# A change to a kernel

A Trainium2 kernel in raw Bass. Each change is traced through the code before it is run; then its result is given, and at the end why.

## The inputs

From the reference program:

~~~python
D_MODEL = 1024
BATCH = 1
SEQ = 256
DEPTH = 2
N_RET_HEADS = 4
RET_HEAD_DIM = 128
RET_WIDTH = N_RET_HEADS * RET_HEAD_DIM
POOL_WINDOWS = (2, 4, 8, 16)
POOL_GROUP_DIM = 128
POOL_WIDTH = len(POOL_WINDOWS) * POOL_GROUP_DIM
MIX_WIDTH = RET_WIDTH + POOL_WIDTH
IN_WIDTH = 4 * RET_WIDTH + POOL_WIDTH
CHUNK = 128
ROPE_BASE = 10000.0
CONV_WIDTH = 31
D_FF = -(-8 * D_MODEL // (3 * 256)) * 256
EPS = 1e-6
N_EVEN = (DEPTH + 1) // 2
N_ODD = DEPTH // 2
N_MIXERS = 2
CONV_WIDTH_2 = 3
HEAD_DIM = 64
N_Q_HEADS = D_MODEL // HEAD_DIM
N_KV_HEADS = 4
GROUP = N_Q_HEADS // N_KV_HEADS
WINDOW = 128
BLOCK = 128
D_FF_2 = ((8 * D_MODEL // 3 + 255) // 256) * 256
QKV_WIDTH = (N_Q_HEADS + 2 * N_KV_HEADS) * HEAD_DIM
N_CONV_LAYERS = (DEPTH + 1) // 2
N_ATTN_LAYERS = DEPTH // 2
_drawn_inputs = setup_inputs
def setup_inputs(seed=0):
    out = dict(first_inputs(seed))
    for name, value in second_inputs(seed + 1).items():
        if name != "x":
            out[name + "_2"] = value
    return out
def setup_inputs(seed=0):
    import zlib
    import numpy as np
    out = dict(_drawn_inputs(seed))
    spreads = {}
    factors = {'conv_b_pw1': 7.315,
     'conv_b_dw': 3.604,
     'conv_ln_b': 7.818,
     'conv_b_pw2': 4.713,
     'attn_q_gain_2': 5.508,
     'attn_k_gain_2': 7.588,
     'attn_sinks_2': 74.83}
    for name, (base, spread) in spreads.items():
        noise = np.random.default_rng([zlib.crc32(name.encode()), seed]).standard_normal(out[name].shape)
        drawn = base * np.exp(spread * noise) if base else spread * noise
        out[name] = __import__('jax').numpy.asarray(drawn.astype(out[name].dtype))
    for name, factor in factors.items():
        out[name] = (out[name] * factor).astype(out[name].dtype)
    return out
~~~

## The kernel

This version passes the check below. Parts that the changes do not touch are left out, as marked.

~~~python
from contextlib import ExitStack
import numpy as np
import concourse.bass as bass
from concourse import mybir
F32 = mybir.dt.float32
F32R = mybir.dt.float32r
I32 = mybir.dt.int32
ALU = mybir.AluOpType
ACT = mybir.ActivationFunctionType
AX = mybir.AxisListType
P = 128
D = 1024
T = 256
KD = D // P
FF = 2816
KF = FF // P
EPS = 1e-6
PIECE = 1024
CHUNK = 2 * PIECE
RAW = 3
RING = 6
SCR = 12032
TAPS = 12
DIAGS = 24
COLS = {}
# ... lines 26 to 29 left out
    COLS[_name] = _at
    _at += _n
NCOL = _at
C_ID, C_DEC, C_NEG, C_COR, C_INV, C_SGN = 0, 128, 128 + 1024, 1536, 1600, 1601
NCONST = 1602
QG, KG, SK, NROW = 0, 64, 128, 144
# ... lines 36 to 41 left out
HALF_PI = float(np.float32(np.pi / 2))
PI_IN = 3.1415925
class Queue:
    def __init__(self, sem):
        self.sem, self.n, self.items, self.seen = sem, 0, [], {}
    def wait(self, *toks):
        for sem, val in toks:
            if self.seen.get(id(sem), 0) < val:
                self.seen[id(sem)] = val
                self.items.append(lambda e, s=sem, v=val: e.wait_ge(s, v))
    def op(self, fn, *toks):
        self.wait(*toks)
        self.n += 1
        self.items.append(lambda e: fn(e).then_inc(self.sem, 1))
        return (self.sem, self.n)
    def raw(self, fn, *toks):
        self.wait(*toks)
        self.items.append(lambda e: fn(e))
# ... lines 60 to 63 left out
    def __init__(self, aps):
        self.aps, self.free, self.i = aps, [[] for _ in aps], -1
# ... lines 66 to 69 left out
def stretch(ap, axis, n):
    shape = list(ap.shape)
    shape.insert(axis, n)
    return ap.unsqueeze(axis).broadcast_to(shape)
def model_kernel(nc, w, poolw, xT, pos, cols, rows, consts, out):
    ctx = ExitStack()
    with ctx:
        def sb(name, shape, dt=F32):
            return ctx.enter_context(nc.sbuf_tensor(name, shape, dt))
        def sem(name):
            return ctx.enter_context(nc.semaphore(name))
        raw_t = sb("raw_t", [P, RAW, CHUNK])
        hi_t = sb("hi_t", [P, RING, PIECE], F32R)
        lo_t = sb("lo_t", [P, RING, PIECE], F32R)
        h = sb("h", [P, KD, T])
        xh = sb("xh", [P, KD, T], F32R)
        xl = sb("xl", [P, KD, T], F32R)
        fh = sb("fh", [P, KF, T], F32R)
        fl = sb("fl", [P, KF, T], F32R)
        cst = sb("cst", [P, NCONST])
        col = sb("col", [P, NCOL])
        row = sb("row", [P, NROW])
        pw = sb("pw", [P, 4, P])
        one = sb("one", [P, P])
        mh = sb("mh", [P, 32])
        rbc = sb("rbc", [P, T])
# ... lines 96 to 103 stand in the diff
        pe = Queue(sem("s_pe"))
        dve = Queue(sem("s_dve"))
        act = Queue(sem("s_act"))
# ... lines 107 to 122 stand in the diff
        pw_in = load(act, "pw", pw[:, :, :], poolw)
        n_pieces = w.shape[0] * 2
        hi_tok, lo_tok, freed = {}, {}, {}
        def load_chunk(c):
            if c >= w.shape[0]:
                return
            if c >= RAW:
# ... lines 130 to 165 stand in the diff
            b = idle.pop(0)
            pe.wait(*bank_free[b])
            return b, banks[:, b, :]
        def free_bank(b, *toks):
            bank_free[b] = list(toks)
            idle.append(b)
        def mm(out_, l, r_, start, stop, inc=False, toks=(), skip=False):
            fn = lambda e: e.matmul(out_, l, r_, start=start, stop=stop, skip_group_check=skip)
            if inc:
                return pe.op(fn, *toks)
            pe.raw(fn, *toks)
        def mm3(out_, wt, a_hi, a_lo, toks, first, last, stationary_w, end=None, skip=False):
# ... lines 178 to 188 left out
        def product(nk, units, a_hi, a_lo, a_tok, evac, hooks=None):
            hooks = hooks or {}
            late = []
            ready = not hooks
            for u, n in enumerate(units):
# ... lines 194 to 199 stand in the diff
                late.append((u, b, ps, tok))
                if u in hooks:
                    ready = hooks[u]() or ready
                if ready:
                    for item in late:
                        evac(*item)
                    late = []
            assert not late
        ones_tok = dve.op(lambda e: e.memset(one[:, :], 1.0))
        mh_tok = pool.op(lambda e: e.memset(mh[:, :], -0.5))
# ... lines 210 to 233 stand in the diff
                         toks=(ss["t"], ones_tok))
            ss["read"] = [tok]
            a = dve.op(lambda e: e.tensor_scalar(st[:, 0, :], ps[:, 0:2], 1.0 / D, EPS, ALU.mult, ALU.add), tok)
            free_bank(b, a)
            c = pool.op(lambda e: e.tensor_tensor(st[:, 1, :], st[:, 0, :], mh[:, 0:2], ALU.pow), a, mh_tok,
                        *rs["st"])
            rs["st"] = []
            rs["pow"] = c
            for i in range(2 if diagonals else 0):
                rs["dg"] = dve.op(lambda e, i=i: e.tensor_scalar(dg[:, i, :], ident, st[:, 1, i:i + 1], None, ALU.mult),
                                  c, cst_in)
        def rms_b(square=False):
            b, ps = bank()
            tok = mm(ps[:, 0:T], one[:, :], dg[:, :, :].rearrange("p a b -> p (a b)"), True, True, inc=True,
                     toks=(rs["dg"],))
            rs["t"] = dve.op(lambda e: e.tensor_copy(rbc[:, :], ps[:, 0:T]), tok, *rs["used"])
            free_bank(b, rs["t"])
# ... lines 251 to 256 stand in the diff
                if extra:
                    extra()
                return True
            return {1: rms_a, 2: last}
# ... lines 261 to 266 stand in the diff
                                                 ALU.subtract), a)
# ... lines 268 to 274 stand in the diff
            def up(u, b, ps, tok):
                i, t, free = t_ring.next()
                j, s, sfree = s_ring.next()
                l, m, mfree = m_ring.next()
                tv = t.rearrange("p (a b) -> p a b", a=2)
                a = dve.op(lambda e: e.tensor_tensor(tv, ps.rearrange("p (a b) -> p a b", a=2),
                                                     stretch(rbc[:, :], 1, 2), ALU.mult), tok, rs["t"], *free)
# ... lines 282 to 304 stand in the diff
                return mm3(ps, wt, fh[:, k, :], fl[:, k, :], f_tok[k], n == 0 and j % 2 == 0, n == KD - 1, True,
                           skip=True)
            def outer(self, blocks=8):
                for _ in range(blocks):
                    self.block(self.at, self.done)
                    self.at += 1
                    if self.at == 8:
# ... lines 312 to 333 stand in the diff
            cosr, sinr = scratch(4 * T, T), scratch(5 * T, T)
            qk = scratch(6 * T, 8 * T).rearrange("p (a b) -> p a b", a=8)
            vt = scratch(14 * T, 4 * T).rearrange("p (a b) -> p a b", a=2)
            gs = scratch(18 * T, 4 * T).rearrange("p (a b) -> p a b", a=4)
            UP = 16 + T
            up = scratch(22 * T, 4 * UP).rearrange("p (a b) -> p a b", a=4)
# ... lines 340 to 463 left out
            for half in range(2):
                b, ps = bank()
                for i in range(2):
                    gi = 2 * half + i
                    tok = mm(ps[:, i * T:(i + 1) * T], pw[:, gi, :], y_ap[gi], True, True, inc=True,
                             toks=(pw_in, y_tok[gi]))
                for i in range(2):
                    gi = 2 * half + i
                    a = act.op(lambda e, gi=gi, i=i, ps=ps: e.activation(
                        fh[:, 4 + gi, :], ps[:, i * T:(i + 1) * T], ACT.Copy, scale=colv("pool_s", gi)), tok, col_in)
                for i in range(2):
                    gi = 2 * half + i
                    c = dve.op(lambda e, gi=gi, i=i, ps=ps: e.scalar_tensor_tensor(
                        fl[:, 4 + gi, :], ps[:, i * T:(i + 1) * T], colv("pool_s", gi),
# ... lines 478 to 484 stand in the diff
                b, ps = bank()
                tok = mm(ps, one[:, :], oT[:, 2 * pr:2 * pr + 2, :], True, True, inc=True, toks=(o_tok[pr],))
                a = dve.op(lambda e, pr=pr, ps=ps: e.scalar_tensor_tensor(
                    oT[:, 2 * pr:2 * pr + 2, :], two(ps), -1.0 / P, oT[:, 2 * pr:2 * pr + 2, :], ALU.mult, ALU.add),
                    tok)
# ... lines 490 to 523 left out
        def conformer():
            UP = 32 + T
# ... lines 526 to 583 left out
            def taps():
                u, l, ub, d, diags = todo.pop(0)
                b, ps = bank()
                for n, (i, dgk, k, x) in enumerate(diags):
                    tok = mm(ps[:, 0:T], dgk, ub[:, 2 + k:2 + k + T], n == 0, n == TAPS - 1, inc=True, toks=(x, d))
                    dgr.free[i] = [tok]
                u_r.free[l].append(tok)
                dw_tok[u] = dve.op(lambda e: e.tensor_tensor(dw[:, u, :], ps[:, 0:T], dw[:, u, :], ALU.add), tok,
                                   sums[u])
                free_bank(b, dw_tok[u])
# ... lines 594 to 612 left out
            for i in range(2):
                for j in range(8):
                    tok = mm(ps[:, i:i + 1], dsq[:, j, i * P:(i + 1) * P], one[:, 0:1], j == 0, j == 7,
                             inc=(j == 7), toks=(q_tok[j // 2],))
            a = dve.op(lambda e, ps=ps: e.tensor_scalar(st[:, 0, :], ps[:, 0:2], 1.0 / D, EPS, ALU.mult, ALU.add), tok)
            free_bank(b, a)
            c = pool.op(lambda e: e.tensor_tensor(st[:, 1, :], st[:, 0, :], mh[:, 0:2], ALU.pow), a)
            for i in range(2):
                d = dve.op(lambda e, i=i: e.tensor_scalar(dg[:, i, :], ident, st[:, 1, i:i + 1], None, ALU.mult), c)
# ... lines 622 to 628 stand in the diff
                    q_tok[i])
                for j in (2 * i, 2 * i + 1):
                    s = act.op(lambda e, j=j: e.activation(dsq[:, j, :], dw[:, j, :], ACT.Silu,
                                                           scale=colv("ln_g", j), bias=colv("ln_b", j)), a)
                    put_f(j, dsq[:, j, :], (s,))
# ... lines 634 to 640 stand in the diff
            u_r = Slots([scratch(i * UP, UP) for i in range(2)])
            o0 = 2 * UP
            tb = Slots([scratch(o0 + i * T, T) for i in range(2)])
            tc = Slots([scratch(o0 + 2 * T + i * T, T) for i in range(2)])
            y_r = Slots([scratch(o0 + 4 * T + i * T, T) for i in range(2)])
            pads = [pool.op(lambda e, i=i: e.memset(u_r.aps[i][:, 0:8], 0.0), f_tok[KF - 1][1]) for i in range(2)]
            y_of = {}
            def evac(u, b, ps, tok):
                j = u // 2
                if u % 2 == 0:
                    i, t, free = tb.next()
                    l, ub, ufree = u_r.next()
                    m, y, yfree = y_r.next()
                    a = dve.op(lambda e, t=t: e.tensor_tensor(t, ps[:, 0:T], rb2[:, :], ALU.mult), tok, rs["t"], *free)
                    c = dve.op(lambda e, t=t: e.tensor_tensor(ub[:, 8:UP], ps[:, T:2 * T], t, ALU.mult), a, pads[l],
                               *ufree)
                    free_bank(b, c)
# ... lines 658 to 680 stand in the diff
                o[0] += n
                return scr[:, o[0] - n:o[0]]
            qn = take(2 * D).rearrange("p (a b) -> p a b", a=2)
            kv = take(1024).rearrange("p (a b) -> p a b", a=2)
            kd = take(1024).rearrange("p (a b) -> p a b", a=2)
            qT = take(8 * T).rearrange("p (a b) -> p a b", a=8)
# ... lines 687 to 693 stand in the diff
            r2 = take(32)
            start = f_tok[KF - 1][1]
            g8t = dve.op(lambda e: e.tensor_scalar(g8, row[:, QG:QG + 64], 0.125, None, ALU.mult), row_in, start)
            def project(middle=None):
                bs = [bank(), bank()]
# ... lines 699 to 714 left out
            def heads(ap):
                return ap.rearrange("p (a b) -> p a b", b=64)
# ... lines 717 to 760 left out
            def q_scale(c, qb, q_mm):
                toks = []
                for i in range(2):
                    dst = qn[:, i, c * 512:(c + 1) * 512]
# ... lines 765 to 768 left out
            def q_norm(c, i, tok):
                sq_free = (kd_t[i],) if c == 0 else (q_done[0, i],)
                q_done[c, i] = head_norm(heads(qn[:, i, c * 512:(c + 1) * 512]), 8, (tok, *sq_free),
                                         r2[:, 16 * i:16 * i + 16], heads(sqb[i]), g8, g8t)
            q0 = q_scale(0, *project())
            for i in range(2):
                q_norm(0, i, q0[i])
            q1b, q1_mm = project(k_transposes)
            q_transposes(0)
# ... lines 778 to 792 stand in the diff
                        r = slice(64 * odd, 64 * odd + 64)
                        ps = bs[odd][1]
# ... lines 795 to 800 stand in the diff
                    a = dve.op(lambda e, odd=odd, ps=ps, slope=slope: e.scalar_tensor_tensor(s[:, odd, 1:385], negd, slope, ps[:, 0:384],
                                                                ALU.mult, ALU.add), tok, start, *sc_free[p % 2])
                    free_bank(bs[odd][0], a)
                nm, den = small[p % 2][:, 0:4], small[p % 2][:, 4:8]
                m0 = dve.op(lambda e: e.tensor_reduce(nm[:, 0:2], s[:, :, 0:129], AX.X, ALU.max), a, sunk[p],
                            *small_free[p % 2])
                m1 = dve.op(lambda e: e.tensor_reduce(nm[:, 2:4], s[:, :, 129:386], AX.X, ALU.max), a)
                m = dve.op(lambda e: e.tensor_scalar(nm, nm, -1.0, None, ALU.mult), m0, m1)
                for c in range(4):
                    part, odd = c // 2, c % 2
                    span = s[:, odd, 0:129] if part == 0 else s[:, odd, 129:386]
# ... lines 812 to 817 stand in the diff
                for odd in range(2):
# ... lines 819 to 825 stand in the diff
                        a = dve.op(lambda e, dst=dst, ps=ps: e.tensor_copy(dst, ps[:, 0:384]), tok, *pT_free[p % 2])
                    else:
                        a = act.op(lambda e, dst=dst, ps=ps: e.activation(dst, ps[:, 0:384], ACT.Copy), tok, *pT_free[p % 2])
                    free_bank(b, a)
                    toks.append(a)
                sc_free[p % 2] = [tok]
                pTt[p] = toks
            def values(p):
# ... lines 834 to 911 stand in the diff
        @block.sync
        def _(e):
            sp.play(e)
        @block.gpsimd
        def _(e):
            pool.play(e)
        @block.scalar
        def _(e):
            act.play(e)
        @block.vector
        def _(e):
# ... lines 923 to 926 left out
def kernel(**inputs):
# ... lines 928 to 932 left out
    def tiles(w):
        k, n = w.shape
        return w.reshape(k // 128, 128, n // 128, 128).transpose(1, 2, 0, 3)
# ... lines 936 to 940 left out
    def outer(w, order, n):
        t = tiles(w)[:, :, list(order), :]
        return _np.concatenate([flat(t[:, :, 0:n].transpose(0, 2, 1, 3)), flat(t[:, :, n:])], axis=1)
    def mixed(*parts):
        return flat(_np.stack(parts, axis=2))
# ... lines 946 to 948 left out
    pw1 = a["conv_w_pw1"][0]
    gu2 = a["ffn_w_gate_up_2"]
    def ffn(gate, up, down):
        return [mixed(tiles(gate), tiles(up)), flat(tiles(down))]
# ... lines 953 to 962 stand in the diff
    w = _np.concatenate(parts, axis=1)
    w = _np.ascontiguousarray(w.reshape(128, -1, CHUNK).transpose(1, 0, 2))
    def column(v):
        return _np.asarray(v).reshape(-1, 128).T
    cols = _np.ascontiguousarray(_np.concatenate([
# ... lines 968 to 973 left out
    pos = _np.ascontiguousarray(_np.broadcast_to(a["positions"].reshape(1, 256), (128, 256)))
    xT = _np.ascontiguousarray(a["x"][0].T.reshape(8, 128, 256).transpose(1, 0, 2))
# ... lines 976 to 996 left out
    aps = [nc.dram_tensor(n, v.shape, _mybir.dt.from_np(v.dtype), kind="ExternalInput").ap()
# ... lines 998 to 1003 left out
~~~

## The check

Each version is built for the chip and then run in the instruction-level simulator with its race detector on. The run must end, and the outputs must be finite and agree with the reference within bounds. A version can fail by a data race, a semaphore race, a deadlock, NaN or inf, wrong values, a read of memory that it has not written, or a refusal by the build. The simulator fills memory that was never written with NaN and refuses most reads of bytes that still belong to an earlier tile.

## Change 1, to the kernel above

~~~diff
--- before.py
+++ after.py
@@ -96,8 +96,11 @@
         rb2 = sb("rb2", [P, T])
         ssum = sb("ssum", [P, T])
         sq = sb("sq", [P, 2, T])
-        dg = sb("dg", [P, 2, P])
-        st = sb("st", [P, 2, 2])
+        dg4 = sb("dg", [P, 4, P])
+        dg = dg4[:, 0:2, :]
+        st = sb("st", [P, 6, 2])
+        ssum2 = sb("ssum2", [P, T])
+        gg = sb("gg", [P, KD])
         scr = sb("scr", [P, SCR])
         banks = ctx.enter_context(nc.psum_tensor("banks", [P, 8, 512], F32))
         ident = cst[:, C_ID:C_ID + P]
@@ -107,16 +110,20 @@
         pool = Queue(sem("s_pool"))
         sp = Queue(sem("s_sp"))
         s_raw = [sem(f"s_raw{i}") for i in range(RAW)]
-        s_ld = {n: sem("s_ld_" + n) for n in ("x", "cst", "col", "row", "pw", "pos")}
+        s_ld = {n: sem("s_ld_" + n) for n in ("x0", "x1", "cst", "col", "row", "pw", "pos")}
+        s_first = sem("s_first")
         s_out = sem("s_out")
         def colv(name, i):
             return col[:, COLS[name] + i:COLS[name] + i + 1]
         def load(q, name, dst, src):
             q.raw(lambda e: e.dma_start(dst, src).then_inc(s_ld[name], 16))
             return (s_ld[name], 16)
-        x_in = load(sp, "x", h[:, :, :], xT)
+        col_in = load(act, "col", col[:, :], cols)
+        x_in = [load(sp, "x0", h[:, 0:4, :], xT[:, 0:4, :])]
+        sp.raw(lambda e: e.dma_start(raw_t[:, 0, 0:PIECE], w[0, :, 0:PIECE]).then_inc(s_first, 16))
+        x_in.append(load(sp, "x1", h[:, 4:8, :], xT[:, 4:8, :]))
+        sp.raw(lambda e: e.dma_start(raw_t[:, 0, PIECE:CHUNK], w[0, :, PIECE:CHUNK]).then_inc(s_raw[0], 16))
         cst_in = load(act, "cst", cst[:, :], consts)
-        col_in = load(act, "col", col[:, :], cols)
         row_in = load(act, "row", row[:, :], rows)
         posi = scr[:, 0:T].bitcast(I32)
         pos_in = load(act, "pos", posi, pos)
@@ -130,36 +137,52 @@
                 for p in (2 * (c - RAW), 2 * (c - RAW) + 1):
                     sp.wait(hi_tok[p], lo_tok[p])
             sp.raw(lambda e: e.dma_start(raw_t[:, c % RAW, :], w[c]).then_inc(s_raw[c % RAW], 16))
-        def split(p):
-            if p >= n_pieces:
-                return
-            c, r = p // 2, p % RING
-            src = raw_t[:, c % RAW, (p % 2) * PIECE:(p % 2 + 1) * PIECE]
-            arrived = (s_raw[c % RAW], 16 * (c // RAW + 1))
-            slot_free = [freed[p - RING]] if p >= RING else []
-            hi_tok[p] = act.op(lambda e: e.activation(hi_t[:, r, :], src, ACT.Copy), arrived, *slot_free)
-            lo_tok[p] = dve.op(lambda e: e.tensor_tensor(lo_t[:, r, :], src, hi_t[:, r, :].bitcast(F32), ALU.subtract),
-                               arrived, *slot_free, hi_tok[p])
+        def arrived(p):
+            return (s_first, 16) if p == 0 else (s_raw[p // 2 % RAW], 16 * (p // 2 // RAW + 1))
+        def slot_free(p):
+            return [freed[p - RING]] if p >= RING else []
+        def raw_of(p):
+            return raw_t[:, p // 2 % RAW, (p % 2) * PIECE:(p % 2 + 1) * PIECE]
+        def split_hi(p):
+            hi_tok[p] = act.op(lambda e: e.activation(hi_t[:, p % RING, :], raw_of(p), ACT.Copy), arrived(p),
+                               *slot_free(p))
+        def split_lo(p):
+            lo_tok[p] = dve.op(lambda e: e.tensor_tensor(lo_t[:, p % RING, :], raw_of(p),
+                                                         hi_t[:, p % RING, :].bitcast(F32), ALU.subtract),
+                               arrived(p), *slot_free(p), hi_tok[p])
             if p % 2:
-                load_chunk(c + RAW)
+                load_chunk(p // 2 + RAW)
         class Stream:
             g = 0
+            flushed = 0
             @classmethod
             def take(cls, n):
                 p, r = cls.g // 8, cls.g % 8
                 cls.g += n
-                if r >= 3:
+                if r >= 3 and cls.flushed < p:
+                    cls.flushed = p
                     flush()
                 s = slice(r * P, (r + n) * P)
                 return p, hi_t[:, p % RING, s], lo_t[:, p % RING, s], (r + n == 8)
-        pending = []
+        pending, lo_next, later = [], [], []
         def release(p, tok):
             freed[p] = tok
-            flush()
-            pending.append(p - 1 + RING)
+            if p - 1 + RING < n_pieces:
+                pending.append(p - 1 + RING)
         def flush():
             while pending:
-                split(pending.pop(0))
+                split_hi(pending[0])
+                if lo_next:
+                    split_lo(lo_next.pop(0))
+                lo_next.append(pending.pop(0))
+            if len(freed) >= n_pieces - RING:
+                while lo_next:
+                    split_lo(lo_next.pop(0))
+            if later:
+                later.pop(0)()
+        def drain():
+            while later:
+                later.pop(0)()
         bank_free = [[] for _ in range(8)]
         idle = list(range(8))
         def bank():
@@ -194,6 +217,8 @@
                 b, ps = bank()
                 for t in range(n):
                     for k in range(nk):
+                        if a_tok[k] is None or a_tok[k][1] is None:
+                            drain()
                         wt = Stream.take(1)
                         tok = mm3(ps[:, t * T:(t + 1) * T], wt, a_hi[:, k, :], a_lo[:, k, :], a_tok[k],
                                   k == 0, k == nk - 1, True)
@@ -210,24 +235,36 @@
         x_tok = [None] * KD
         ss = {}
         sqs = Slots([sq[:, 0, :], sq[:, 1, :]])
-        def prep(k, gain, gi, src_tok, square=True, use_x=True):
-            if use_x:
-                a = act.op(lambda e: e.activation(xh[:, k, :], h[:, k, :], ACT.Copy, scale=colv(gain, gi + k)),
-                           *src_tok, col_in)
-                b = dve.op(lambda e: e.scalar_tensor_tensor(xl[:, k, :], h[:, k, :], colv(gain, gi + k),
+        def prep(k, gain, src_tok, put_off, squares=None):
+            a = act.op(lambda e: e.activation(xh[:, k, :], h[:, k, :], ACT.Copy, scale=gain(k)), *src_tok, col_in)
+            def lo():
+                b = dve.op(lambda e: e.scalar_tensor_tensor(xl[:, k, :], h[:, k, :], gain(k),
                                                             xh[:, k, :].bitcast(F32), ALU.mult, ALU.subtract), a)
                 x_tok[k] = (a, b)
-            if square:
+            def square():
+                one_square(k, ssum, "t", src_tok, None)
+                if squares:
+                    one_square(k, ssum2, "t2", src_tok, squares)
+            if put_off:
+                later.append(lo)
+            else:
+                lo()
+            later.append(square)
+        def one_square(k, dst, key, src_tok, scale):
+            by = {} if scale is None else {"scale": scale(k)}
+            if k == 0:
+                ss[key] = act.op(lambda e: e.activation(dst[:, :], h[:, 0, :], ACT.Square, **by), *src_tok,
+                                 *ss.get("read", []))
+            else:
                 i, buf, free = sqs.next()
-                if k == 0:
-                    ss["t"] = act.op(lambda e: e.activation(ssum[:, :], h[:, 0, :], ACT.Square), *src_tok,
-                                     *ss.get("read", []))
-                else:
-                    s = act.op(lambda e: e.activation(buf, h[:, k, :], ACT.Square), *src_tok, *free)
-                    ss["t"] = dve.op(lambda e: e.tensor_tensor(ssum[:, :], ssum[:, :], buf, ALU.add), s, ss["t"])
-                    sqs.free[i] = [ss["t"]]
+                s = act.op(lambda e: e.activation(buf, h[:, k, :], ACT.Square, **by), *src_tok, *free)
+                ss[key] = dve.op(lambda e: e.tensor_tensor(dst[:, :], dst[:, :], buf, ALU.add), s, ss[key])
+                sqs.free[i] = [ss[key]]
+        def gain_of(name, first):
+            return lambda k: colv(name, first + k)
         rs = {"used": [], "st": []}
         def rms_a(diagonals=True):
+            drain()
             b, ps = bank()
             for i in range(2):
                 tok = mm(ps[:, i:i + 1], ssum[:, i * P:(i + 1) * P], one[:, 0:1], True, True, inc=True,
@@ -251,6 +288,29 @@
             rs["used"] = []
             if square:
                 rs["t"] = dve.op(lambda e: e.tensor_tensor(rb2[:, :], rbc[:, :], rbc[:, :], ALU.mult), rs["t"])
+        def double_a():
+            drain()
+            b, ps = bank()
+            for n, sums in enumerate((ssum, ssum2)):
+                for i in range(2):
+                    tok = mm(ps[:, 2 * n + i:2 * n + i + 1], sums[:, i * P:(i + 1) * P], one[:, 0:1], True, True,
+                             inc=True, toks=(ss["t"], ss["t2"]))
+            ss["read"] = [tok]
+            rs["h_read"] = [ss["t"], ss["t2"], x_tok[KD - 1][1]]
+            a = dve.op(lambda e: e.tensor_scalar(st[:, 0, :], ps[:, 0:2], 1.0 / D, EPS, ALU.mult, ALU.add), tok,
+                       rs["pow"])
+            m2 = dve.op(lambda e: e.tensor_scalar(st[:, 2, :], ps[:, 2:4], 1.0 / D, None, ALU.mult))
+            free_bank(b, m2)
+            r1 = pool.op(lambda e: e.tensor_tensor(st[:, 3, :], st[:, 0, :], mh[:, 0:2], ALU.pow), a)
+            t = pool.op(lambda e: e.tensor_tensor(st[:, 4, :], st[:, 3, :], st[:, 3, :], ALU.mult), r1)
+            t = pool.op(lambda e: e.tensor_tensor(st[:, 4, :], st[:, 4, :], st[:, 2, :], ALU.mult), t, m2)
+            t = pool.op(lambda e: e.tensor_scalar(st[:, 4, :], st[:, 4, :], EPS, None, ALU.add), t)
+            t = pool.op(lambda e: e.tensor_tensor(st[:, 5, :], st[:, 4, :], mh[:, 0:2], ALU.pow), t)
+            t = pool.op(lambda e: e.tensor_tensor(st[:, 1, :], st[:, 3, :], st[:, 5, :], ALU.mult), t)
+            for n in range(4):
+                src = st[:, 3 if n < 2 else 1, n % 2:n % 2 + 1]
+                rs["dg"] = dve.op(lambda e, n=n, src=src: e.tensor_scalar(dg4[:, n, :], ident, src, None, ALU.mult),
+                                  t, cst_in, *rs.get("dg_free", []))
         def rms_hooks(square=False, extra=None):
             def last():
                 rms_b(square)
@@ -261,6 +321,13 @@
         def scratch(off, n):
             return scr[:, off:off + n]
         f_tok = [None] * KF
+        def put_hi(k, src, tok):
+            f_tok[k] = (act.op(lambda e: e.activation(fh[:, k, :], src, ACT.Copy), tok), None)
+        def put_lo(k, src):
+            a = f_tok[k][0]
+            f_tok[k] = (a, dve.op(lambda e: e.tensor_tensor(fl[:, k, :], src, fh[:, k, :].bitcast(F32),
+                                                            ALU.subtract), a))
+            return f_tok[k][1]
         def put_f(k, src, toks, n=1):
             a = act.op(lambda e: e.activation(fh[:, k:k + n, :], src, ACT.Copy), *toks)
             b = dve.op(lambda e: e.tensor_tensor(fl[:, k:k + n, :], src, fh[:, k:k + n, :].bitcast(F32),
@@ -268,7 +335,7 @@
             for i in range(n):
                 f_tok[k + i] = (a, b)
             return b
-        def ffn(next_gain, gi, square=True, use_x=True):
+        def ffn(next_gain, squares=None):
             t_ring = Slots([scratch(i * 512, 512) for i in range(3)])
             s_ring = Slots([scratch(1536 + i * T, T) for i in range(2)])
             m_ring = Slots([scratch(2048 + i * T, T) for i in range(2)])
@@ -282,23 +349,31 @@
                 free_bank(b, a)
                 rs["used"] = [a]
                 c = act.op(lambda e: e.activation(s, t[:, 0:T], ACT.Silu), a, *sfree)
-                d = dve.op(lambda e: e.tensor_tensor(m, s, t[:, T:2 * T], ALU.mult), c, *mfree)
-                t_ring.free[i] = s_ring.free[j] = [d]
-                m_ring.free[l] = [put_f(u, m, (d,))]
+                def gate():
+                    d = dve.op(lambda e: e.tensor_tensor(m, s, t[:, T:2 * T], ALU.mult), c, *mfree)
+                    t_ring.free[i] = s_ring.free[j] = [d]
+                    put_hi(u, m, d)
+                def rest():
+                    m_ring.free[l] = [put_lo(u, m)]
+                later.extend((gate, rest))
             product(KD, [2] * KF, xh, xl, x_tok, up, rms_hooks())
             def down(u, b, ps, tok):
                 a = dve.op(lambda e: e.tensor_tensor(h[:, u, :], ps[:, 0:T], h[:, u, :], ALU.add), tok)
                 free_bank(b, a)
-                prep(u, next_gain, gi, (a,), square, use_x)
+                if next_gain:
+                    prep(u, next_gain, (a,), u < 7, squares)
+                else:
+                    sp.raw(lambda e: e.dma_start(out[:, u, :], h[:, u, :]).then_inc(s_out, 16), a)
             product(KF, [1] * KD, fh, fl, f_tok, down)
         class OutProduct:
-            def __init__(self, order, n_outer, next_gain, gi, bias=None):
+            def __init__(self, order, n_outer, next_gain, bias=None):
                 self.order, self.n_outer = order, n_outer
-                self.next_gain, self.gi, self.bias = next_gain, gi, bias
+                self.next_gain, self.bias = next_gain, bias
                 self.banks, self.done, self.at = None, 0, 0
             def block(self, j, n):
                 if self.banks is None:
                     self.banks = [bank() for _ in range(4)]
+                    drain()
                 k = self.order[n]
                 wt = Stream.take(1)
                 ps = self.banks[j // 2][1][:, (j % 2) * T:(j % 2 + 1) * T]
@@ -312,22 +387,25 @@
                         self.at, self.done = 0, self.done + 1
             def finish(self):
                 while self.done < self.n_outer:
-                    self.outer()
+                    self.outer(8 - self.at)
                 for pair in range(4):
                     for j in (2 * pair, 2 * pair + 1):
                         for n in range(self.n_outer, KD):
                             tok = self.block(j, n)
                     b, ps = self.banks[pair]
                     bias = self.bias
-                    for j in (2 * pair, 2 * pair + 1):
-                        src = ps[:, (j % 2) * T:(j % 2 + 1) * T]
-                        if bias is None:
-                            a = dve.op(lambda e, j=j, src=src: e.tensor_tensor(h[:, j, :], src, h[:, j, :], ALU.add), tok)
-                        else:
+                    pair_h = h[:, 2 * pair:2 * pair + 2, :]
+                    if bias is None:
+                        a = dve.op(lambda e, pair_h=pair_h, ps=ps: e.tensor_tensor(pair_h, ps.rearrange("p (a b) -> p a b", a=2), pair_h,
+                                                             ALU.add), tok)
+                    else:
+                        for j in (2 * pair, 2 * pair + 1):
+                            src = ps[:, (j % 2) * T:(j % 2 + 1) * T]
                             a = dve.op(lambda e, bias=bias, j=j, src=src: e.scalar_tensor_tensor(
                                 h[:, j, :], src, colv(bias, j), h[:, j, :], ALU.add, ALU.add), tok, col_in)
-                        prep(j, self.next_gain, self.gi, (a,))
                     free_bank(b, a)
+                    for j in (2 * pair, 2 * pair + 1):
+                        prep(j, self.next_gain, (a,), pair < 3)
         def retention():
             cos, sin = scratch(0, T), scratch(T, T)
             w0, w1 = scratch(2 * T, T), scratch(3 * T, T)
@@ -478,7 +556,7 @@
                         fh[:, 4 + gi, :].bitcast(F32), ALU.mult, ALU.subtract), a)
                     f_tok[4 + gi] = (a, c)
                 free_bank(b, a, c)
-            product_out = OutProduct((4, 5, 6, 7, 0, 1, 2, 3), 4, "ffn_g", 0)
+            product_out = OutProduct((4, 5, 6, 7, 0, 1, 2, 3), 4, gain_of("ffn_g", 0))
             product_out.outer(4)
             sq_tok, d_tok = [], []
             for pr in range(2):
@@ -622,7 +700,7 @@
             b, ps = bank()
             tok = mm(ps[:, 0:T], one[:, :], dg[:, :, :].rearrange("p a b -> p (a b)"), True, True, inc=True,
                      toks=(d,))
-            product_out = OutProduct(range(KD), 4, "ffn_g", 8, bias="b_pw2")
+            product_out = OutProduct(range(KD), 3, gain_of("ffn_g", 8), bias="b_pw2")
             for i in range(4):
                 a = dve.op(lambda e, i=i, ps=ps: e.tensor_tensor(
                     dw[:, 2 * i:2 * i + 2, :], stretch(ps[:, 0:T], 1, 2), dw[:, 2 * i:2 * i + 2, :], ALU.mult), tok,
@@ -634,7 +712,7 @@
                 if i == 3:
                     free_bank(b, a)
                 if i < 2:
-                    product_out.outer(16)
+                    product_out.outer(8 + 4 * i)
             product_out.finish()
         def short_conv():
             UP = 8 + T
@@ -658,23 +736,46 @@
                     tb.free[i] = [c]
                     d = act.op(lambda e, y=y: e.activation(y, ub[:, 6:6 + T], ACT.Copy, scale=colv("w_c3", j)), c,
                                *yfree)
-                    d = dve.op(lambda e, y=y: e.scalar_tensor_tensor(y, ub[:, 7:7 + T], colv("w_c3", 8 + j), y,
-                                                                ALU.mult, ALU.add), d)
-                    d = dve.op(lambda e, y=y: e.scalar_tensor_tensor(y, ub[:, 8:8 + T], colv("w_c3", 16 + j), y,
-                                                                ALU.mult, ALU.add), d)
-                    u_r.free[l] = [d]
-                    y_of[j] = (m, y, d)
+                    def taps():
+                        f = dve.op(lambda e: e.scalar_tensor_tensor(y, ub[:, 7:7 + T], colv("w_c3", 8 + j), y,
+                                                                    ALU.mult, ALU.add), d)
+                        f = dve.op(lambda e: e.scalar_tensor_tensor(y, ub[:, 8:8 + T], colv("w_c3", 16 + j), y,
+                                                                    ALU.mult, ALU.add), f)
+                        u_r.free[l] = [f]
+                        y_of[j] = (m, y, f)
+                    later.append(taps)
                 else:
+                    if j not in y_of:
+                        drain()
                     m, y, yt = y_of[j]
                     i, t, free = tc.next()
                     a = dve.op(lambda e, t=t: e.tensor_tensor(t, ps[:, 0:T], rbc[:, :], ALU.mult), tok, rs["t"], *free)
                     free_bank(b, a)
                     rs["used"] = [a]
-                    c = dve.op(lambda e, t=t, y=y: e.tensor_tensor(t, t, y, ALU.mult), a, yt)
-                    y_r.free[m] = [c]
-                    tc.free[i] = [put_f(j, t, (c,))]
-            product(KD, [2, 1] * KD, xh, xl, x_tok, evac, rms_hooks(square=True))
-            OutProduct(range(KD), 4, "ffn2_g", 0).finish()
+                    def gate():
+                        c = dve.op(lambda e: e.tensor_tensor(t, t, y, ALU.mult), a, yt)
+                        y_r.free[m] = [c]
+                        put_hi(j, t, c)
+                    def rest():
+                        tc.free[i] = [put_lo(j, t)]
+                        res[j] = dve.op(lambda e: e.scalar_tensor_tensor(h[:, j, :], h[:, j, :], colv("fin_g", j),
+                                                                         r1b, ALU.mult, ALU.mult),
+                                        rs["r1b"], *rs["h_read"])
+                    later.extend((gate, rest))
+            res = {}
+            r1b = scratch(SCR - T, T)
+            def double_b():
+                b, ps = bank()
+                tok = mm(ps, one[:, :], dg4[:, :, :].rearrange("p a b -> p (a b)"), True, True, inc=True,
+                         toks=(rs["dg"],))
+                rs["r1b"] = dve.op(lambda e: e.tensor_copy(r1b, ps[:, 0:T]), tok)
+                t = dve.op(lambda e: e.tensor_copy(rbc[:, :], ps[:, T:2 * T]), *rs["used"])
+                rs["used"] = []
+                free_bank(b, t)
+                rs["t"] = dve.op(lambda e: e.tensor_tensor(rb2[:, :], rbc[:, :], rbc[:, :], ALU.mult), t)
+                return True
+            product(KD, [2, 1] * KD, xh, xl, x_tok, evac, {1: double_a, 3: double_b})
+            OutProduct(range(KD), 3, gain_of("ffn2_g", 0)).finish()
         def attention():
             o = [0]
             def take(n):
@@ -687,7 +788,6 @@
             kT = take(4 * T).rearrange("p (a b) -> p a b", a=4)
             sc = [take(2 * 386).rearrange("p (a b) -> p a b", a=2) for _ in range(2)]
             pT = [take(768).rearrange("p (a b) -> p a b", a=2) for _ in range(2)]
-            on = [take(T) for _ in range(2)]
             small = [take(8) for _ in range(2)]
             g8 = take(64)
             r1 = take(32)
@@ -778,15 +878,16 @@
             q1 = q_scale(1, q1b, q1_mm)
             rs["st"] = [q1[1]]
             negd = cst[:, C_NEG:C_NEG + 384]
-            sunk, exps, pTt, ont = {}, {}, {}, {}
-            sc_free, pT_free, on_free, small_free = [[], []], [[], []], [[], []], [[], []]
+            sunk, exps, normed, pTt, val_bank = {}, {}, {}, {}, {}
+            sc_free, pT_free, small_free = [[], []], [[], []], [[], []]
             def put_sinks(p):
                 s = sc[p % 2]
                 both = row[:, SK + 2 * p:SK + 2 * p + 2]
                 sunk[p] = pool.op(lambda e: e.tensor_copy(s[:, :, 0:386:385], stretch(both, 2, 2)), row_in, start,
                                   *sc_free[p % 2])
+            sc_bank = {}
             def scores(p):
-                s, g = sc[p % 2], p // 2
+                g = p // 2
                 bs = [bank(), bank()]
                 for part in range(2):
                     for odd in range(2):
@@ -795,6 +896,10 @@
                         dst, q_ap = (ps[:, 0:P], qT[r, p, 0:P]) if part == 0 else (ps[:, P:3 * P], qT[r, p, P:T])
                         k_ap = kT[r, g, 0:P] if part == 0 else kT[r, g, :]
                         tok = mm(dst, q_ap, k_ap, True, True, inc=True, toks=(qT_t[p // 2], kT_t[g // 2]))
+                sc_bank[p] = bs, tok
+            def softmax(p):
+                s = sc[p % 2]
+                bs, tok = sc_bank[p]
                 for odd in range(2):
                     slope = float(2.0 ** (-8.0 * (2 * p + odd + 1) / 16))
                     ps = bs[odd][1]
@@ -812,6 +917,16 @@
                     x = act.op(lambda e, c=c, span=span: e.activation(span, span, ACT.Exp, bias=nm[:, c:c + 1],
                                                       accum_out=den[:, c:c + 1]), m)
                 exps[p] = x
+            def divide(p):
+                s = sc[p % 2]
+                den = small[p % 2][:, 4:8]
+                a = dve.op(lambda e: e.reciprocal(den, den), exps[p])
+                for c in range(4):
+                    part, odd = c // 2, c % 2
+                    span = s[:, odd, 1:129] if part == 0 else s[:, odd, 129:385]
+                    x = dve.op(lambda e, c=c, span=span: e.tensor_scalar(span, span, den[:, c:c + 1], None, ALU.mult), a)
+                small_free[p % 2] = [x]
+                normed[p] = x
             def weigh(p):
                 s = sc[p % 2]
                 toks = []
@@ -819,7 +934,7 @@
                     b, ps = bank()
                     for part in range(3):
                         src = s[:, odd, 1 + part * P:1 + (part + 1) * P]
-                        tok = pe.op(lambda e, part=part, ps=ps, src=src: e.transpose(ps[:, part * P:(part + 1) * P], src, ident), exps[p],
+                        tok = pe.op(lambda e, part=part, ps=ps, src=src: e.transpose(ps[:, part * P:(part + 1) * P], src, ident), normed[p],
                                     cst_in)
                     dst = pT[p % 2][:, odd, :]
                     if odd:
@@ -834,78 +949,76 @@
                 g = p // 2
                 vs = [kv[:, m_, 256 + 64 * g:256 + 64 * g + 64] for m_ in range(2)]
                 b, ps = bank()
+                pr = [pT[p % 2][:, :, k * P:(k + 1) * P] for k in range(3)]
+                two = [ps[0:64, k * T:(k + 1) * T].rearrange("p (a b) -> p a b", a=2) for k in range(2)]
+                mm(two[0], vs[0], pr[0], True, True, toks=(*pTt[p], *kvt))
+                mm(two[1], vs[0], pr[1], True, False)
+                tok = mm(two[1], vs[1], pr[2], False, True, inc=True)
+                pT_free[p % 2] = [tok]
+                val_bank[p] = b, ps, tok
+            def outputs(p):
+                b, ps, tok = val_bank[p]
+                by_head = ps[0:64, :].rearrange("p (a h b) -> p a h b", a=2, h=2)
                 for odd in range(2):
-                    pr = [pT[p % 2][:, odd, k * P:(k + 1) * P] for k in range(3)]
-                    lo, up = ps[:, odd * 64:odd * 64 + 64], ps[:, P + odd * 64:P + odd * 64 + 64]
-                    mm(lo, pr[0], vs[0], True, True, toks=(*pTt[p], *kvt))
-                    mm(up, pr[1], vs[0], True, False)
-                    tok = mm(up, pr[2], vs[1], False, True, inc=True)
-                pT_free[p % 2] = [tok]
-                den = small[p % 2][:, 4:8]
-                a = dve.op(lambda e: e.reciprocal(den, den), exps[p])
-                dst = on[p % 2]
-                a = dve.op(lambda e: e.tensor_tensor(heads(dst), heads(ps[:, 0:T]), stretch(den, 2, 64), ALU.mult),
-                           tok, a, *on_free[p % 2])
-                free_bank(b, a)
-                small_free[p % 2] = [a]
-                ont[p] = a
-            def outputs(p):
-                b, ps = bank()
-                for i in range(2):
-                    src = on[p % 2][:, i * P:(i + 1) * P]
-                    tok = pe.op(lambda e, i=i, src=src: e.transpose(ps[:, i * P:(i + 1) * P], src, ident), ont[p])
-                on_free[p % 2] = [tok]
-                c = put_f(p, ps[:, 0:T], (tok,))
+                    r = slice(64 * odd, 64 * odd + 64)
+                    dst = fh[r, p, :].rearrange("p (a b) -> p a b", a=2)
+                    a = act.op(lambda e, dst=dst, odd=odd: e.activation(dst, by_head[:, :, odd, :], ACT.Copy), tok)
+                for odd in range(2):
+                    r = slice(64 * odd, 64 * odd + 64)
+                    hi = fh[r, p, :].bitcast(F32).rearrange("p (a b) -> p a b", a=2)
+                    dst = fl[r, p, :].rearrange("p (a b) -> p a b", a=2)
+                    c = dve.op(lambda e, dst=dst, hi=hi, odd=odd: e.tensor_tensor(dst, by_head[:, :, odd, :], hi, ALU.subtract), a)
                 free_bank(b, c)
-            product_out = OutProduct(range(KD), 6, "ffn2_g", 8)
+                f_tok[p] = (a, c)
+            product_out = OutProduct(range(KD), 6, gain_of("ffn2_g", 8))
             put_sinks(0)
             put_sinks(1)
             scores(0)
             q_transposes(1)
+            softmax(0)
             for p in range(8):
+                divide(p)
                 if p < 7:
                     scores(p + 1)
-                if p < 2:
-                    q_norm(1, p, q1[p])
                 weigh(p)
                 if p < 6:
                     put_sinks(p + 2)
+                if p >= 2:
+                    product_out.outer(4)
+                values(p)
+                if p < 7:
+                    softmax(p + 1)
+                if p < 2:
+                    q_norm(1, p, q1[p])
                 if p == 2:
                     q_transposes(2)
                     q_transposes(3)
                 if p >= 2:
                     product_out.outer(4)
-                values(p)
-                if p >= 2:
-                    product_out.outer(4)
                 outputs(p)
             product_out.finish()
-        for c in range(RAW):
-            load_chunk(c)
+        load_chunk(1)
+        load_chunk(2)
         for k in range(KD):
-            prep(k, "mix_g", 0, (x_in,))
-        for p in range(RING - 1):
-            split(p)
+            prep(k, gain_of("mix_g", 0), (x_in[k // 4],), False)
+            if k % 4 == 3:
+                split_hi(k // 4)
+                split_lo(k // 4)
+        drain()
+        for p in range(2, RING - 1):
+            split_hi(p)
+            split_lo(p)
+        gg_tok = dve.op(lambda e: e.tensor_tensor(gg[:, :], col[:, COLS["fin_g"]:COLS["fin_g"] + KD],
+                                                  col[:, COLS["mix2_g"]:COLS["mix2_g"] + KD], ALU.mult), col_in)
+        act.wait(gg_tok)
         retention()
-        ffn("mix_g", 8)
+        ffn(gain_of("mix_g", 8))
         conformer()
-        ffn("mix_g", 0, use_x=False)
-        rms_a()
-        rms_b()
-        sqk = rs["t"]
-        for k in range(KD):
-            a = dve.op(lambda e, k=k: e.scalar_tensor_tensor(h[:, k, :], h[:, k, :], colv("fin_g", k), rbc[:, :],
-                                                             ALU.mult, ALU.mult), sqk, ss["t"])
-            rs["used"] = [a]
-            prep(k, "mix2_g", 0, (a,))
+        ffn(lambda k: gg[:, k:k + 1], squares=gain_of("fin_g", 0))
         short_conv()
-        ffn("mix2_g", 8)
+        ffn(gain_of("mix2_g", 8))
         attention()
-        outs = []
-        def last_prep(k, gain, gi, src_tok, square, use_x):
-            sp.raw(lambda e: e.dma_start(out[:, k, :], h[:, k, :]).then_inc(s_out, 16), *src_tok)
-        prep = last_prep
-        ffn("", 0)
+        ffn(None)
         sp.wait((s_out, 16 * KD))
         assert Stream.g == 8 * n_pieces
         block = ctx.enter_context(nc.Block())
@@ -953,10 +1066,10 @@
     parts = [flat(tiles(w_in[:, 0:1024])), flat(strips(w_in[:, 1024:1536])), flat(tiles(w_in[:, 2048:2560])),
              flat(tiles(w_in[:, 1536:2048])), outer(a["mix_w_out"][0], (4, 5, 6, 7, 0, 1, 2, 3), 4)]
     parts += ffn(a["ffn_w_gate"][0], a["ffn_w_up"][0], a["ffn_w_down"][0])
-    parts += [mixed(tiles(pw1[:, 0:1024]), tiles(pw1[:, 1024:2048])), outer(a["conv_w_pw2"][0], range(8), 4)]
+    parts += [mixed(tiles(pw1[:, 0:1024]), tiles(pw1[:, 1024:2048])), outer(a["conv_w_pw2"][0], range(8), 3)]
     parts += ffn(a["ffn_w_gate"][1], a["ffn_w_up"][1], a["ffn_w_down"][1])
     parts += [mixed(tiles(c_in[:, 0:1024]), tiles(c_in[:, 2048:3072]), tiles(c_in[:, 1024:2048])),
-              outer(a["conv_w_out_2"][0], range(8), 4)]
+              outer(a["conv_w_out_2"][0], range(8), 3)]
     parts += ffn(gu2[0][:, 0:2816], gu2[0][:, 2816:], a["ffn_w_down_2"][0])
     parts += [flat(strips(qkv[:, 1024:1536])), flat(strips(qkv[:, 0:1024])), outer(a["attn_w_o_2"][0], range(8), 6)]
     parts += ffn(gu2[1][:, 0:2816], gu2[1][:, 2816:], a["ffn_w_down_2"][1])
~~~

### Trace

1. The hunks, in order:
 - Buffers: `dg4` [P,4,P] with `dg` as its first half, `st` [P,6,2], `ssum2`, `gg`.
 - Loads: `x0`/`x1`, `s_first`, and chunk 0 split into two DMAs.
 - Stream: `split` becomes `split_hi`/`split_lo`; `flush` also pops one entry of a new list `later`; `drain` empties it.
 - `product`: drains if a token is None.
 - `prep`/`one_square`: low parts and squares deferred.
 - `double_a`: six `st` rows, four diagonals.
 - `put_hi`/`put_lo`. ffn `up`: the gate multiply and the split go into `later`. ffn `down`: output DMA when there is no gain.
 - `OutProduct`: drain, paired add. Outer counts 4 become 3, with matching host packing.
 - `short_conv`: deferred taps, gate and `res`; `double_b`.
 - Attention: `divide`, transposed value product, `outputs` writing `fh`/`fl` halves.
 - Start: reordered loads, `gg`, no separate final norm between models.

2. Does chunk 0 confuse `s_raw[0]`? Piece 0 waits `(s_first, 16)`. Piece 1 waits `(s_raw[0], 16)`, which only the second-half DMA raises. Chunk 3 is issued after `sp.wait(hi_tok[p], lo_tok[p])` for pieces 0 and 1, so `s_raw[0]` stands at 16 before it climbs to 32. Only one DMA is in flight per `s_raw` semaphore, as the Trainium skill's DMA page asks. Closed.

3. Is `gg` written before ACT uses it as a scale? DVE writes it after `col_in`, and `act.wait(gg_tok)` stands before every later ACT item. The DVE reader in `lo` waits `a`, an ACT token behind that wait. Closed.

4. Does `double_a` leave an `st` row unordered? `a` waits `tok` and `rs["pow"]`. `m2` follows on DVE and reads PSUM columns 2:4, already covered by `tok`. Pool row 3 waits `a`; rows 4, 4, 4, 5, 1 each wait on the preceding Pool token, and the second row 4 operation also waits `m2`. The diagonals wait the last Pool token. PE's old read of `dg` ended before the `rbc` copy that DVE waited for. Pool touches no PSUM. Closed.

5. `double_b` at hook 3: units 0 to 3 hold four banks and the statistic takes a fifth, so eight suffice. `rs["r1b"]` exists before the first `evac`, because `ready` turns true only at hook 3.

6. Short conv rings under deferral. At the batch, u=0 queues taps0. u=1 finds `j not in y_of` and drains, then queues gate0 and rest0. u=2 queues taps1. u=3 drains again and queues gate1 and rest1. Unit 4 consumes 16 tiles, hence two flushes, which empty the list. The two-slot `u_r`, `y_r` and `tc` rings therefore see updated `free` lists when reused at j=2. The steady rate is three flushes against three entries per j. This place holds because of its drains.

7. Does ffn `up` have the same protection? Its rings are `t_ring` with 3 slots, `s_ring` with 2 (`scratch(1536 + i * T, T) for i in range(2)`) and `m_ring` with 2. `c = act.op(... activation(s, t[:, 0:T], ACT.Silu), a, *sfree)` is issued at once. The reader of `s`, `d = ... tensor_tensor(m, s, t[:, T:2 * T], ALU.mult)`, sits in `gate`, and so does `t_ring.free[i] = s_ring.free[j] = [d]`. Both wait for a pop from `later`.

8. First trips of the first ffn. The hooks are `{1: rms_a, 2: last}`. `rms_a` drains at u=1, before any `up`, and only `last` gives True. At u=2, `for item in late: evac(*item)` therefore calls up(0), up(1), up(2) back to back, with no `Stream.take`, so no flush and no drain between them.
 - up(0): t slot 0, s slot 0, m slot 0; Silu0 issued; gate0 and rest0 queued.
 - up(1): t 1, s 1, m 1; Silu1 issued; gate1 and rest1 queued.
 - up(2): t 2, s 0, m 0. `s_ring.free[0]` has not been set, since gate0 has not run, so `sfree` is empty. Silu2 waits only `a` of unit 2 and writes s slot 0.

9. Can gate0 already have been issued? Six entries are in `later` after the batch and the first is gate0. It enters the DVE queue at the first flush of unit 3, behind a0, a1 and a2. Its wait is Silu0's token `c`. Silu2 waits a2 on DVE, which precedes gate0. Nothing makes Silu2 wait for gate0, and gate0 does not wait for Silu2.

10. Could another wait order the pair by accident? In that flush `split_hi` adds an ACT item, but the `split_lo` popped from `lo_next` belongs to a piece whose high half was issued at an earlier flush, before Silu0. Its `slot_free` is an older PE token. No wait between a2 and gate0 reaches Silu2's count. Even if one did, the order would be Silu2 before gate0, which destroys silu of unit 0 instead of saving it.

11. Does the None check in `product` rescue it? `a_tok` there is `x_tok`, whose pairs are complete by then, so no drain. A middle trip: each unit has 16 tiles, two flushes, and adds two entries. At up(3) the list holds gate1, rest1, gate2, rest2, and Silu3 writes s slot 1 while gate1 is outstanding. At up(10), gate8 is outstanding and Silu10 writes s slot 0. At up(21), gate19 is outstanding and slot 1 is overwritten. The lag never shrinks.

12. The other two rings. `t` slot 0 is reused at u=3, after gate0 was popped, so its free list is current. `m` slot 0 is written by gate2, which follows rest1 in DVE order; rest1 waited on unit 1's ACT high part, which waited for gate1, issued behind rest0 on DVE, and rest0 waited on the ACT high part of unit 0. Both hold; only `s_ring` is short.

13. Is the left-out body of `Slots.next` able to help? The token that would protect slot 0 does not exist when up(2) asks for it, and the two-entry ring must return to slot 0 on its third call. The finding does not rest on those lines.

14. Remaining places briefly. Conv outer counts: 8+12 blocks, then `self.outer(8 - self.at)` realigns 20 to 24, matching n=3 packing. Attention `fh[r, p, :]` halves start at partitions 0 and 64, with matching PSUM rows 0:64 of `by_head` as source; `outputs` orders ACT, then DVE, then `free_bank`.

15. Weighing. The missing order between Silu2's write and gate0's read of s slot 0 exists on every schedule, from the first ffn. It would also spoil the values of nearly every hidden unit, but the race detector meets the unordered pair first. The forecast is a data race on the `s_ring` scratch between ACT and DVE, with wrong values as the runner-up.

Verdict before the run: it fails with a data race (chance of passing: 7 in 100).

### Result

The version failed with a data race.

~~~text
RaceCondition: Single-core race (core 0)
READ(xh) without proper synchronization with prior op WRITE(xh) which is Activation instruction #72, but this READ is only synchronized with Activation instructions through #70.
Prior Instruction I-1227 : ACT Activation wait:S[s_dve]>=130 out=[dt.float32r@xh_set+1024:[[2048, 128], [1, 256]]] in=[dt.float32@h_set+1024:[[2048, 128], [1, 256]], 0, dt.float32@col_set+20:[[400, 128], [1, 1]], 0] func=ActivationFunctionType.Copy  update:S[s_act]++1
Current Instruction I-6378 :  PE Matmult out=[dt.float32@banks_set+2048:[[4096, 128], [1, 256]]] in=[dt.float32r@xh_set+1024:[[2048, 128], [1, 256]], dt.float32r@hi_t_set+4608:[[6144, 128], [1, 128]]] start_tensor_calc=False stop_tensor_calc=False tile_size=(128, 128) tile_position=(0, 0) 
~~~

## Trying a fix

The message sets a PE read of xh at +1024, block k=4, against ACT #72, the `prep` write of that block; PE had synchronised through #70. `prep` issues the high part at once but, for `pair < 3` or `u < 7`, leaves `x_tok[k] = (a, b)` to `lo` in `later`. The old pair stays meanwhile, so the None test in `product` neither drains nor makes PE wait for #72. From the second `ffn` on, `f_tok[20]` and `f_tok[21]` go stale alike behind `gate`. The entry must become None when its data is put off; this arms the existing drain only where needed. Separately, `up(2)` reuses the first of two `s_ring` slots before gate 0, as steps 8 and 9 found; three slots are needed. `OutProduct` already drains before its first block.

~~~diff
--- before.py
+++ after.py
@@ -237,4 +237,5 @@
         sqs = Slots([sq[:, 0, :], sq[:, 1, :]])
         def prep(k, gain, src_tok, put_off, squares=None):
+            x_tok[k] = None
             a = act.op(lambda e: e.activation(xh[:, k, :], h[:, k, :], ACT.Copy, scale=gain(k)), *src_tok, col_in)
             def lo():
@@ -338,6 +339,6 @@
         def ffn(next_gain, squares=None):
             t_ring = Slots([scratch(i * 512, 512) for i in range(3)])
-            s_ring = Slots([scratch(1536 + i * T, T) for i in range(2)])
-            m_ring = Slots([scratch(2048 + i * T, T) for i in range(2)])
+            s_ring = Slots([scratch(1536 + i * T, T) for i in range(3)])
+            m_ring = Slots([scratch(2304 + i * T, T) for i in range(2)])
             def up(u, b, ps, tok):
                 i, t, free = t_ring.next()
@@ -350,4 +351,5 @@
                 rs["used"] = [a]
                 c = act.op(lambda e: e.activation(s, t[:, 0:T], ACT.Silu), a, *sfree)
+                f_tok[u] = None
                 def gate():
                     d = dve.op(lambda e: e.tensor_tensor(m, s, t[:, T:2 * T], ALU.mult), c, *mfree)
~~~

A consumer now meets None, drains, and waits for the new pair. With three `s_ring` slots, `up(3)` reuses slot 0 only after two flushes have issued gate 0 and rest 0, and the same lag holds later. The rings end at 2816 of 12032 columns. The risks are a left-out reader that meets None in attention, though the last down unit has at least two flushes for the two remaining entries, and another race that the first one hid. A pass is likelier than not. Chance of passing: 77 in 100.

The patched version passed the check.

The run confirms a version with all three hunks; it was not run on a chip, and no run tested a hunk alone. The token reset cures the fault. It gives up part of the deferral, since the first None empties `later`, squares included. "`f_tok[20]` and `f_tok[21]` go stale alike" is false: the flush at tile 19 issues gate 20, so `put_hi` stores None and tile 20 drains. "three slots are needed" is too strong: issuing gate 0 earlier would do.

## Why change 1 failed

A wait on an old token does not cover a newer write to the same buffer; the rule follows from the code and the message. Before the change `prep` stored each new pair in the call that issued both writes. A chip would be harmed (not run). `s_ring` follows a like rule: a slot may be rewritten only by a write that is ordered after its last reader, and the old `up` issued that reader at once, so its token was there to wait on.

The trace in hindsight. The forecast of a data race was right, but its cause was not the reported one: step 15 names the `s_ring` scratch between ACT and DVE, while the message names `xh` between ACT and PE. Step 15 is also false in "the race detector meets the unordered pair first". Step 11 looked at the None check only after the drain in `rms_a`, where the tokens are complete; units 0 and 1 were never tried.

The finding of steps 7 to 12 stands in the printed code, though no message confirms it. The patched version does not have it: with three slots, slot 0 returns at up(3), after gate0 was issued. The reset of `f_tok[u]` is a safeguard that the printed order did not need.

To carry over. When a change defers the assignment of a token kept in a reused table, check what the entry holds from the previous phase at the first read: a guard against None does not catch an old token.
